# A change to a kernel

A Trainium2 kernel in raw Bass. Each change is traced through the code before it is run; then its result is given, and at the end why.

## The inputs

From the reference program:

~~~python
D_MODEL = 1024
BATCH = 1
SEQ = 256
DEPTH = 1
ATTN_HEADS = 8
ATTN_KV_GROUPS = 2
HEAD_DIM = 64
IDX_HEADS = 4
IDX_DIM = 64
TOPK_MAX = 256
Q_BLOCK = 128
NUM_BUCKETS = 32
MAX_DISTANCE = 128
HGRN_HEADS = 4
HGRN_DIM = 128
HGRN_CHUNK = 64
CONV_W = 512
CONV_K = 3
D_FF = 4 * D_MODEL
ATTN_W = ATTN_HEADS * HEAD_DIM
KV_W = ATTN_KV_GROUPS * HEAD_DIM
HGRN_W = HGRN_HEADS * HGRN_DIM
N_BRANCH = 3
EPS = 1e-6
SPLITS = (ATTN_W, KV_W, KV_W,
          IDX_HEADS * IDX_DIM, IDX_DIM, IDX_HEADS,
          HGRN_W, HGRN_W, HGRN_W, HGRN_W,
          CONV_W, CONV_W, CONV_W,
          N_BRANCH * D_MODEL)
D_IN_PROJ = sum(SPLITS)
DEPTH_2 = 2
CHUNK = 64
QBLOCK = 128
H_FOX = 8
H_CHK = 8
N_LEFT_CHUNKS = 8
BAND = (N_LEFT_CHUNKS + 1) * CHUNK
REL_CLIP = 256
N_REL = CHUNK - 1 + REL_CLIP + 1
FORGET_BIAS = 3.0
H_SB = 8
H_MLA = 8
Q_LORA = 384
KV_LORA = 256
NOPE_DIM = 64
ROPE_DIM = 32
V_DIM = 64
ROPE_THETA = 10000.0
D_FF_2 = 4 * D_MODEL
N_EVEN = (DEPTH_2 + 1) // 2
def setup_inputs(seed=0):
    out = dict(first_inputs(seed))
    for name, value in second_inputs(seed + 1).items():
        if name != "x":
            out[name + "_2"] = value
    return out
def setup_inputs(seed=0):
    import zlib
    import numpy as np
    out = dict(_drawn_inputs(seed))
    spreads = {}
    factors = {'q_norm_g': 8.0,
     'k_norm_g': 8.0,
     'hgrn_norm_g': 8.0,
     'ln_mlp_g': 3.003,
     'norm_mix_2': 2.672,
     'rel_bias_2': 4.986,
     'q_norm_2': 8.0,
     'kv_norm_2': 7.033}
    for name, (base, spread) in spreads.items():
        noise = np.random.default_rng([zlib.crc32(name.encode()), seed]).standard_normal(out[name].shape)
        drawn = base * np.exp(spread * noise) if base else spread * noise
        out[name] = __import__('jax').numpy.asarray(drawn.astype(out[name].dtype))
    for name, factor in factors.items():
        out[name] = (out[name] * factor).astype(out[name].dtype)
    return out
~~~

## The kernel

This version passes the check below. Parts that the changes do not touch are left out, as marked.

~~~python
from contextlib import ExitStack
import concourse.bass as bass
import numpy as np
from concourse import mybir
F32 = mybir.dt.float32
F32R = mybir.dt.float32r
I32 = mybir.dt.int32
ALU = mybir.AluOpType
ACT = mybir.ActivationFunctionType
AX = mybir.AxisListType
P = 128
S = 256
# ... lines 13 to 90 left out
def model(nc, stream, const, small, pos, relb, rb2, gfin, x_in, scratch, decay, out):
    with ExitStack() as ctx:
        def sb(name, shape, dt=F32):
            return ctx.enter_context(nc.sbuf_tensor(name, shape, dt))
        sems = {}
        def sem(name):
            if name not in sems:
                sems[name] = ctx.enter_context(nc.semaphore(name))
            return sems[name]
# ... lines 100 to 105 left out
        Y = [sb("y_hi", [P, 2, 4, S], F32R), sb("y_lo", [P, 2, 4, S], F32R)]
# ... lines 107 to 109 left out
        bm = sb("bm", [P, 8, 3 * P])
# ... lines 111 to 113 left out
        ps = ctx.enter_context(nc.psum_tensor("ps", [P, 8, 512], F32))
        W0, W1, W2, W3 = 4, 5, 6, 7
        at = [0]
# ... lines 117 to 123 left out
        def c3(ap, **k):
            return ap.rearrange("p (a b) -> p a b", **k)
# ... lines 126 to 150 left out
        Lb = c3(att[:, 0:1024], a=2)
        Pb = c3(att[:, 1024:2048], a=2)
# ... lines 153 to 155 left out
        PTb = c3(turned, a=2)
# ... lines 157 to 180 left out
        assert at[0] < after_kvw
# ... lines 182 to 198 left out
        sba = [c3(bm[:].rearrange("p a b -> p (a b)")[:, 768 * p:768 * p + 768], a=2) for p in range(4)]
        sbn = c3(area(768), a=2)
        assert at[0] < after_kvw, (at[0], after_kvw)
        qTm = c3(arena[:, 0:2048], a=8)
        unit_r = Y[0][:, 1, 3, 0:P]
        mask_r = Y[0][:, 1, 3, P:S]
        nsuf_r = Y[1][:, 1, 3, 0:P]
        sbn_hi, sbn_lo = [c3(y[:, 0, 0:3, :].rearrange("p a b -> p (a b)"), a=2) for y in Y]
# ... lines 207 to 218 left out
        nmx = stat[:, 84:100]
        sums = stat[:, 100:116]
# ... lines 221 to 232 left out
        mix_no = {f"u{b}{half}": 2 * i + half for i, b in enumerate(BRANCHES) for half in range(2)}
        emptied = [n for n in JOBS if JOBS[n]["kind"] in "TF" and not n.startswith("wo") and n not in by_vector
                   and n not in mix_no and n not in WIDE]
        wide_no = {(n, h): 2 * i + h for i, n in enumerate(WIDE) for h in range(2)}
# ... lines 237 to 242 left out
        for n in JOBS:
            pair_of[n] = c % 2
            c += 2 if n in WIDE else {"M": HALVES, "O": 2}.get(JOBS[n]["kind"], 1)
        la_at = [[(W2 + k // 2, (k % 2) * S) for k in range(3)], [(W2, k * S) for k in range(2)]]
        latent = [[y[:, 1, 0:3, :] for y in Y], [h[:, 0:2, :] for h in hT]]
        G_LAT = (G_CQ, G_CKV)
        def mixed_at(kt):
            return (kt + 4) % KT
        STEPS = 6
        def heads(a, n):
            h, i = divmod(n, 3)
            t = min(i, 1)
            pairs = (2 * h, 2 * h + 1) if i == 0 else (2 * h + i - 1,)
# ... lines 256 to 269 stand in the diff
            steps_ab[at] = [(2, n + 2)]
        steps_ab_v = {at: [s for s in steps_ab[at] if s not in ((1, 5), (2, -1))] for at in steps_ab}
        steps_ab_v.update({(22, 1): [(1, 5)], (24, 1): [(2, 2)], (25, 1): ()})
        steps_cd = {(24 + (n + 1) // 2, (n + 1) % 2): [(3, n)] for n in range(-1, 8)}
        SB_SCORES = {8: 0, 10: 1, 13: 2, 17: 3}
        SB_SUMS = {10: 0, 13: 1, 16: 2, 19: 3}
        SB_BANK = (W0, W2, W0, W0)
# ... lines 277 to 289 left out
        def _(sp):
# ... lines 291 to 328 left out
            sp.dma_start(bm[:, :, P:3 * P], bass.AP(decay.tensor, 0, [[0, P], [S, 8], [1, S]])).then_inc(sem("fx_all"), 16)
# ... lines 330 to 342 left out
        def _(pe):
# ... lines 344 to 365 left out
            idx = {n: i for i, (n, _) in enumerate(pairs)}
# ... lines 367 to 371 left out
            def unit(name, k, X, mid=None):
# ... lines 373 to 399 left out
                else:
                    w = j["cols"]
                    kts = range(k * j["kpu"], min((k + 1) * j["kpu"], j["nkt"]))
# ... lines 403 to 411 left out
            def first_units(i, jobs):
# ... lines 413 to 420 left out
                for kts in (range(0, KT // 2), range(KT // 2, KT)):
                    for no, (u, o, opens, wide) in enumerate(outs):
# ... lines 423 to 435 left out
                        if wide:
                            for kt in kts:
                                m = pe.matmul(o[:, 0:S], wlo[:, u % RING, kt * P:(kt + 1) * P], hT[0][:, kt, :],
                                              start=False, stop=kt == KT - 1)
                        if kts.start:
# ... lines 441 to 444 left out
            def y_of(slot):
                def f(kt, t):
                    c = slice(t * P, (t + 1) * P)
                    return Y[0][:, slot, kt, c], Y[1][:, slot, kt, c]
                return f
            def tr(o, i, n=P):
                return pe.transpose(o, i, cst[0:n, C_ID:C_ID + n])
            def turn_x(i, half):
                for b in (2 * half, 2 * half + 1):
                    for t in range(TT):
                        if b == 2 * half:
                            pe.wait_ge(sem("x_ok"), 4 * (i - 1) + TT * half + t + 1)
                        for k in (2 * b, 2 * b + 1):
                            m = tr(ps[:, W0 + b, (k % 2) * S + t * P:(k % 2) * S + (t + 1) * P],
                                   x[:, t, k * P:(k + 1) * P])
                    m.then_inc(sem("n_tr"), 1)
            def turn_mixed(half):
                pe.wait_ge(sem("mixed"), 5 + half)
                for b in (2 * half, 2 * half + 1):
                    for k in (2 * b, 2 * b + 1):
                        for t in range(TT):
                            m = tr(ps[:, W0 + b, (k % 2) * S + t * P:(k % 2) * S + (t + 1) * P],
                                   mixed[:, t, k * P:(k + 1) * P])
                    m.then_inc(sem("mx_tr"), 1)
            def first_turn():
                for t in range(TT):
                    pe.wait_ge(sem("n_x" if t else "n_x0"), 1)
                    for k in range(4):
                        m = tr(ps[:, W0 + k, t * P:(t + 1) * P], x_n[:, t, k * P:(k + 1) * P])
# ... lines 474 to 478 left out
            def second_turn():
                pe.wait_ge(sem("n_lo"), 2)
                for b in (2, 3):
                    for t in range(TT):
                        if b == 2:
                            pe.wait_ge(sem("n_x" if t else "n_x0"), 2)
                        for k in (2 * b, 2 * b + 1):
                            m = tr(ps[:, W0 + b, (k % 2) * S + t * P:(k % 2) * S + (t + 1) * P],
# ... lines 487 to 507 left out
            def att_logits(a, n, q, k):
                t, hs = heads(a, n)
                N = STEPS * a + n
                if a == 2 and n in (0, 3):
                    pe.wait_ge(sem("evac_v"), 4 + n // 3)
                if N >= 1:
                    pe.wait_ge(sem("att_nmx"), N)
                w = P * (t + 1)
                for i, (p, j, h) in enumerate(hs):
                    c = i // 2 * w
                    m = pe.matmul(ps[:, W0 + j, c:c + w], q(h, t), k(h, w), start=True, stop=True)
                m.then_inc(sem("att_qk"), 1)
            def att_turn(a, n):
                N = STEPS * a + n
                pe.wait_ge(sem("att_nrm"), N + 1)
                if n >= 1 or a == 2:
                    pe.wait_ge(sem("att_ptc"), N)
                for c in range(4):
                    m = tr(ps[:, W2, c * P:(c + 1) * P], Pb[:, n % 2, c * P:(c + 1) * P])
                m.then_inc(sem("att_tr"), 1)
            def att_values(a, n, v):
                t, hs = heads(a, n)
                N = STEPS * a + n
                pe.wait_ge(sem("att_ptc"), N + 1)
                if n in (0, 3) and N >= 1:
                    pe.wait_ge(sem("y_lo"), Y_DONE[a] + n // 3)
                for kt in range(t + 1):
                    for i, (p, j, h) in enumerate(hs):
                        c = i * (t + 1) + kt
                        at = p % 2 * S + t * P
# ... lines 538 to 543 stand in the diff
                if n >= 2:
                    att_values(a, n - 2, v)
                if 1 <= n <= STEPS:
                    att_turn(a, n - 1)
            def tok_to_feat(src):
                for b in range(2):
                    for k in (2 * b, 2 * b + 1):
                        for t in range(TT):
                            m = tr(ps[:, W0 + b, (k % 2) * S + t * P:(k % 2) * S + (t + 1) * P],
# ... lines 553 to 561 left out
            def dsa_q(h, t):
                g = slice(64 * (h // 4), 64 * (h // 4) + 64)
                return qTd[g, h % 4, t * P:(t + 1) * P]
            def dsa_k(h, w):
                return kTd[64 * (h // 4):64 * (h // 4) + 64, 0:w]
            def dsa_v(h, kt):
                return kvw[:, kt, P + 64 * (h // 4):P + 64 * (h // 4) + 64]
            def hgrn(stage, g):
                if stage == 0:
                    pe.wait_ge(sem("hg_f"), 1)
                    for i in range(2):
                        for t in range(TT):
                            c = slice(t * P, (t + 1) * P)
                            m = pe.matmul(ps[:, W0, (2 * i + t) * P:(2 * i + t + 1) * P], c3(hW, a=4)[:, 2 * g + i, c],
                                          c3(hF, a=4)[:, 2 * g + i, c], start=True, stop=True)
                    m.then_inc(sem("hg_a"), 1)
                    for t in range(TT):
                        for i in range(2):
                            m = tr(ps[:, W1, (2 * t + i) * P:(2 * t + i + 1) * P],
                                   c3(hX, a=4)[:, 2 * g + i, t * P:(t + 1) * P])
                    m.then_inc(sem("hg_kt"), 1)
                elif stage == 1:
# ... lines 584 to 589 left out
                    for i in range(2):
                        c = slice((2 * g + i) * P, (2 * g + i + 1) * P)
                        for n in range(NHB - 1):
                            t, b = divmod(n, P // HB)
                            r = slice(b * HB, (b + 1) * HB)
                            m = pe.matmul(ps[:, W0 + b, (2 * i + t) * P:(2 * i + t + 1) * P], khT[r, t, c], hin[r, t, c],
                                          start=True, stop=True)
                    m.then_inc(sem("hg_u"), 1)
                else:
                    pe.wait_ge(sem("hg_s"), 14 * g + 8)
                    for t in range(TT):
                        for i in range(2):
                            hd, c = 2 * g + i, (2 * t + i) * P
                            pe.matmul(ps[:, W3, c:c + P], hA[i][:, t, :], hin[:, t, hd * P:(hd + 1) * P],
                                      start=(t, i) == (0, 0), stop=True, skip_group_check=True)
                    for t in range(TT):
                        for i in range(2):
                            hd, c = 2 * g + i, (2 * t + i) * P
                            for b in range(P // HB):
                                n = t * (P // HB) + b
                                if n == 0:
                                    continue
                                pe.wait_ge(sem("hg_s"), 14 * g + 2 * (n - 1) + i + 1)
                                m = pe.matmul(ps[b * HB:(b + 1) * HB, W3, c:c + P],
# ... lines 614 to 622 left out
            for u, (name, k, X) in enumerate(seq):
# ... lines 624 to 636 left out
                if u == 11:
                    pe.wait_ge(sem("evac"), evac_no["iqk"] + 1)
                    for t in range(TT):
                        w = P * (t + 1)
                        for h in range(4):
                            g = slice(64 * (h % 2), 64 * (h % 2) + 64)
                            o = ps[:, (W2 if t == 0 else W0) + h % 2, (h // 2) * w:(h // 2 + 1) * w]
                            m = pe.matmul(o, iqk[g, h // 2, t * P:(t + 1) * P], iqk[g, 2, 0:w], start=True, stop=True)
                        m.then_inc(sem("idx"), 1)
                if u == 13:
                    pe.wait_ge(sem("qk_n"), 1)
                    pe.wait_ge(sem("idx_r"), 2)
                    for t in range(TT):
                        m = tr(ps[:, W0, t * P:(t + 1) * P], kvw[:, t, 0:P])
                    for j in range(4):
                        for t in range(TT):
# ... lines 653 to 662 stand in the diff
                    hgrn(stage, g)
                if u == H_FROM + 17:
                    pe.wait_ge(sem("hg_y"), 1)
                    tok_to_feat(ho)
            for name in ("wo0", "wo1"):
                for k in range(4):
# ... lines 669 to 675 left out
            def mlp(i):
                base = JOBS[f"mlp{i}"]["u0"]
                def up_first(u):
                    b = [pair_free((f"mlp{i}", 0))]
                    for kts in (range(0, KT // 2), range(KT // 2, KT)):
                        for k in range(3):
                            if kts.start == 0 and k == 1:
                                turn_x(2 * i + 1, 1)
                            if kts.start == 0 and k == 2:
# ... lines 685 to 687 left out
                            for kt in kts:
# ... lines 689 to 692 left out
                            for kt in kts:
                                m = pe.matmul(o[:, 0:S], wlo[:, slot, kt * P:(kt + 1) * P], hT[0][:, kt, :],
                                              start=False, stop=kt == KT - 1)
                            if kts.start:
# ... lines 697 to 718 left out
                def down(g, u, r=0):
                    for k in range(4):
# ... lines 721 to 724 left out
                        for t in range(TT):
                            for q in range(2):
                                kt = 2 * (k % 2) + q
                                m = three(ps[:, W0 + TT * half + t, :], y_of(g % 2)(kt, t),
# ... lines 729 to 735 left out
                def down_last(u):
                    for t in range(TT):
                        for half in range(2):
# ... lines 739 to 744 left out
                            pieces = [(ps[:, W0 + TT * half + t, :], whole, False)]
                            if half == 1 and t == 1:
                                pieces = [(ps[:, W3, left], left, False), (ps[:, 0, left], right, True)]
# ... lines 748 to 853 left out
            def sb_scores(p):
# ... lines 855 to 862 left out
                for keys, queries in ((slice(0, P), slice(0, S)), (slice(P, S), slice(P, S))):
                    at = keys.start + queries.start
# ... lines 865 to 880 left out
            def sb_values():
# ... lines 882 to 884 left out
                for p in range(4):
                    at = (p % 2) * S
# ... lines 887 to 896 left out
            def mla_turn(src, c0, parts=(0, 1)):
                for h4 in parts:
                    if c0 >= 2:
                        pe.wait_ge(sem("ml_T"), c0 + h4 - 1)
                    for h in range(4 * h4, 4 * h4 + 4):
                        for t in range(TT):
                            o = ps[0:96, W0 + 2 * h4 + (h % 4) // 2, (h % 2) * S + t * P:(h % 2) * S + (t + 1) * P]
# ... lines 904 to 907 left out
            for u, (name, k) in enumerate(seq):
                if k == 0 and name in ("uq0", "kn"):
                    pe.wait_ge(sem("la_lo"), 1 if name == "uq0" else 2)
                X = {"uq0": lat(0), "uq1": lat(0), "kn": lat(1), "vn": lat(1)}.get(name, h_all)
# ... lines 912 to 935 left out
                if u in (16, 18):
# ... lines 937 to 942 left out
                    for kt, (b, col) in enumerate(la_at[c]):
                        for t in range(TT):
                            m = tr(ps[:, b, col + t * P:col + (t + 1) * P], (cqt, ckt)[c][:, t, kt * P:(kt + 1) * P])
# ... lines 946 to 952 left out
        def _(act):
# ... lines 954 to 958 left out
            def hi(u, r=0):
# ... lines 960 to 964 left out
                act.activation(whi[:, u % RING, :], raw[:, u % RAW, :], ACT.Copy).then_inc(sem("hi_done"), 1)
            def evac(name, dst, func=ACT.Copy, scale=1.0, wait=None, rows=None):
# ... lines 967 to 984 left out
            def wide_cross(name, h):
# ... lines 986 to 989 left out
                act.activation(to, crossed_half, ACT.Copy).then_inc(sem("w_cross"), 1)
            def hi_x(i, b):
                act.wait_ge(sem("n_tr"), 4 * i + b + 1)
                for k in (2 * b, 2 * b + 1):
                    m = act.activation(hT[0][:, k, :], ps[:, W0 + b, (k % 2) * S:(k % 2 + 1) * S], ACT.Copy,
                                       scale=sml[:, GAIN[i] + k:GAIN[i] + k + 1])
                m.then_inc(sem("n_hi"), 1)
            def squares(i, half):
                for t in range(TT):
                    c = TT * half + t
                    act.wait_ge(sem("x_ok"), 4 * (i - 1) + c + 1)
                    act.activation(junk, x[:, t, half * 512:(half + 1) * 512], ACT.Square,
                                   accum_out=ss[:, c:c + 1]).then_inc(sem("n_ss"), 1)
                    act.wait_ge(sem("n_ss"), TT + 4 * (i - 1) + c + 1)
            def norm(i, half, u=UNITS):
                hi_x(i, 2 * half)
                hi_x(i, 2 * half + 1)
                hi(u)
                squares(i, half)
            def rsqrt(r, v, ready, count, signal):
# ... lines 1010 to 1028 stand in the diff
                    if n >= 2 or a == 2:
                        act.wait_ge(sem("att_pv"), N - 1)
                    act.activation(PTb[:, n % 2, :], ps[:, W2, :], ACT.Copy).then_inc(sem("att_ptc"), 1)
                if n == 5:
                    o_hi(a, 0)
# ... lines 1034 to 1043 stand in the diff
                    act.wait_ge(sem("y_tr"), 2 * no + b + 1)
                    m = act.activation(Y[0][:, slot, 2 * b:2 * b + 2, :], ps[:, W0 + b, :], ACT.Copy,
                                       scale=sml[:, G_H:G_H + 1])
                    m.then_inc(sem("y_hi"), 1)
            act.preload_act_table_set("natural_log_exp_and_others")
            for t in range(TT):
                act.wait_ge(sem(f"x_in{t}"), 16)
                act.activation(arena[:, 2048 + t * 512:2560 + t * 512], x[:, t, 0:512], ACT.Square,
                               accum_out=ss[:, t:t + 1]).then_inc(sem("n_ss"), 1)
                act.wait_ge(sem("n_ss"), t + 1)
                act.wait_ge(sem("n_v"), t + 1)
                link(act.activation(rs[:, t:t + 1], ss[:, t:t + 1], ACT.Ln, bias=nt[:, t:t + 1], scale=1.0 / D))
                act.activation(rs[:, t:t + 1], rs[:, t:t + 1], ACT.Exp, scale=-0.5).then_inc(sem("n_r"), 1)
            act.wait_ge(sem("n_rq"), 1)
            act.activation(y_end[:, 0, 0:512], x[:, 0, 0:512], ACT.Copy, scale=stat[:, 6:7]).then_inc(sem("n_x0"), 1)
            def first_hi_x(k):
                act.wait_ge(sem("n_tr" if k % 2 else "f_tr"), k // 2 + 1)
                act.activation(hT[0][:, k, :], ps[:, W0 + k, 0:S], ACT.Copy,
                               scale=sml[:, GAIN[0] + k:GAIN[0] + k + 1]).then_inc(sem("n_hi" if k % 2 else "f_hi"), 1)
            act.wait_ge(sem("ld_half"), 16)
            act.activation(whi[:, 0, 0:512], raw[:, 0, 0:512], ACT.Copy).then_inc(sem("hi_half"), 1)
            first_hi_x(0)
            act.wait_ge(sem("ld0"), 16)
            act.activation(whi[:, 0, 512:UNIT], raw[:, 0, 512:UNIT], ACT.Copy).then_inc(sem("hi_done"), 1)
# ... lines 1068 to 1071 left out
            act.activation(y_end[:, 0, 512:D], x[:, 0, 512:D], ACT.Copy, scale=stat[:, 6:7]).then_inc(sem("n_x0"), 1)
# ... lines 1073 to 1076 left out
            act.activation(t5_row, ps[0:8, 2, 0:384], ACT.Copy).then_inc(sem("t5_row"), 1)
# ... lines 1078 to 1081 left out
            L1 = {
                "aq": (qraw, ACT.Copy, 1.0, ()), "akv": (kvw, ACT.Copy, 1.0, ()), "iqk": (iqk, ACT.Copy, 1.0, ()),
                "hf": (hz, ACT.Copy, 1.0, ()), "hq": (hqf, ACT.Copy, 1.0, ()),
                "hi": (hin, ACT.Copy, 1.0, ()), "hg": (hgt, ACT.Copy, 1.0, ()),
            }
            for i, b in enumerate(BRANCHES):
                for half in range(2):
                    w = ((("bm_ok", 1),), (("mixed", 2),), ())[i]
                    L1[f"g{b}{half}"] = (gates[b][:, :, half * 512:(half + 1) * 512], ACT.Exp, -1.0, w)
            ends = {last_unit(n): n for n in L1}
            wide_ends = {JOBS[n]["u0"] + 2 * h + 1: (n, h) for n in ("cc", "ch", "cb") for h in range(2)}
            def hi_mixed(b):
                act.wait_ge(sem("mx_tr"), b + 1)
# ... lines 1095 to 1108 stand in the diff
                if u in wide_ends:
                    wide_cross(*wide_ends[u])
                if u in ends and not early:
                    evac(ends[u], *L1[ends[u]])
                    if ends[u][0] == "g":
                        g = L1[ends[u]][0]
                        act.wait_ge(sem("evac"), evac_no[ends[u]] + 1)
                        link(act.activation(g, g, ACT.Ln, bias=bias1))
                        act.activation(g, g, ACT.Exp, scale=-1.0).then_inc(sem("g_ok"), 1)
# ... lines 1118 to 1122 left out
                if u == 13:
                    act.wait_ge(sem("qk_tr"), 1)
                    act.activation(kTd, ps[:, W0, 0:S], ACT.Copy, scale=sml[:, G_K:G_K + 1])
                    act.activation(qTd, ps[:, W1:W1 + 2, :].rearrange("p a (b c) -> p (a b) c", b=2), ACT.Copy,
                                   scale=g8).then_inc(sem("qk_T"), 1)
                if u == 11:
                    for t in range(TT):
                        act.wait_ge(sem("idx"), t + 1)
                        b, w = (W2, P) if t == 0 else (W0, S)
                        act.activation((ir0 if t == 0 else ir1).rearrange("p (a b) c -> p a (b c)", a=2),
                                       ps[:, b:b + 2, 0:2 * w], ACT.Relu).then_inc(sem("idx_r"), 1)
                if u == E_FROM + 1:
                    act.wait_ge(sem("hg_e1"), 1)
                    link(act.activation(hE, hE, ACT.Exp))
                    act.activation(hE, hE, ACT.Ln, bias=bias1).then_inc(sem("hg_ln"), 1)
                if u == E_FROM + 7:
                    act.wait_ge(sem("hg_c"), 1)
                    link(act.activation(hz, hz, ACT.Exp, scale=-1.0))
                    act.activation(hF, hW, ACT.Exp, scale=-1.0)
                if u == E_FROM + 8:
                    link(act.activation(hdT, c3(hE, a=32)[:, :, HB - 1], ACT.Exp, scale=-1.0))
                    link(act.activation(hW, hW, ACT.Exp))
                if u == E_FROM + 9:
                    act.activation(hE, hE, ACT.Exp, scale=-1.0)
                    act.activation(hX, hX, ACT.Exp, scale=-1.0).then_inc(sem("hg_e2"), 1)
                for stage, g in steps_h.get(u, ()):
                    if stage == 0:
                        act.wait_ge(sem("hg_kt"), g + 1)
                        act.activation(khT[:, :, g * S:(g + 1) * S], c3(ps[:, W1, :], a=TT), ACT.Copy).then_inc(sem("hg_ktc"), 1)
                    if stage == 2:
                        act.wait_ge(sem("hg_o"), g + 1)
                        act.activation(o_all[:, :, g * S:(g + 1) * S], c3(ps[:, W3, :], a=TT), ACT.Copy)
                        for i in range(2):
                            for t in range(TT):
                                m = act.activation(up_t[:, t, i * P:(i + 1) * P], ps[:, W3, (2 * t + i) * P:(2 * t + i + 1) * P],
                                                   ACT.Square, accum_out=st20[:, 4 * t + 2 * g + i:4 * t + 2 * g + i + 1])
                        m.then_inc(sem("hg_oc"), 1)
                if u == H_FROM + 12:
                    link(act.activation(hE, hgt.rearrange("p a b -> p (a b)"), ACT.Exp, scale=-1.0))
                    link(act.activation(hE, hE, ACT.Ln, bias=bias1))
                    act.activation(hE, hE, ACT.Exp, scale=-1.0).then_inc(sem("hg_sg"), 1)
# ... lines 1164 to 1166 left out
                if u == H_FROM + 12:
                    act.wait_ge(sem("cv_y"), 1)
                    act.activation(Y[0][:, 1, :, :], cv_y, ACT.Copy).then_inc(sem("cv_hi"), 1)
# ... lines 1170 to 1177 left out
            def mlp(i):
                base = JOBS[f"mlp{i}"]["u0"]
                def up_crossed(half, u, r=0):
# ... lines 1181 to 1184 left out
                    act.activation(crossed[:, half % 2, :, :], ps[:, b:b + 2, S:2 * S],
                                   ACT.Copy).then_inc(sem("m_cross"), 1)
                def up_hi(half, r=0):
# ... lines 1188 to 1191 left out
                    act.activation(Y[0][:, g % 2, 2 * j:2 * j + 2, :], sqr[:, half % 2, :, :],
                                   ACT.Copy).then_inc(sem("m_hi"), 1)
# ... lines 1194 to 1232 left out
            for u in range(29):
# ... lines 1234 to 1244 left out
                if u == 2:
                    act.wait_ge(sem("fx_e"), 1)
                    link(act.activation(fe, fe, ACT.Exp))
                    act.activation(fe, fe, ACT.Ln, bias=bias1[0:8]).then_inc(sem("fx_ln"), 1)
# ... lines 1249 to 1260 left out
            def sb_first(p):
                for j in range(2):
                    act.wait_ge(sem("sb_m"), 2 * p + j + 1)
                    act.activation(sbt[:, j, :], sbt[:, j, :], ACT.Exp).then_inc(sem("sb_e"), 1)
                for j in range(2):
                    act.wait_ge(sem("sb_e"), 2 * p + j + 1)
                    act.activation(sbt[:, j, :], sbt[:, j, :], ACT.Ln, bias=bias1).then_inc(sem("sb_l"), 1)
            def sb_round(p):
                for j in range(2):
                    act.wait_ge(sem("sb_n"), 2 * p + j + 1)
                    act.activation(sbn_hi[:, j, :], sbn[:, j, :], ACT.Copy).then_inc(sem("sb_nh"), 1)
            def sb_second(p):
                act.wait_ge(sem("sb_r"), p + 1)
                act.activation(sba[p], ps[:, SB_BANK[p]:SB_BANK[p] + 2, 0:3 * P], ACT.Exp).then_inc(sem("sb_a"), 1)
            def sb_hi(c):
                act.wait_ge(sem("sb_v"), c + 1)
                act.activation(Y[0][:, 0, 2 * c:2 * c + 2, :], c3(ps[:, W2 + c, :], a=2), ACT.Copy).then_inc(sem("sb_hi"), 1)
            def la_squares(c):
                src = (cqt, ckt[:, :, 0:256])[c]
                act.wait_ge(sem("evac"), evac_no[("cq", "ckv")[c]] + 1)
                for t in range(TT):
                    n = src.shape[2]
                    at = 768 * c + t * n
                    m = act.activation(kfl.rearrange("p a b -> p (a b)")[:, at:at + n], src[:, t, :], ACT.Square,
                                       accum_out=st20[:, 2 * c + t:2 * c + t + 1])
# ... lines 1286 to 1292 left out
            def ml_copy(c):
# ... lines 1294 to 1296 left out
                act.activation(dst[0:96, h:h + 4, :], ps[0:96, b:b + 2, :].rearrange("p a (b c) -> p (a b) c", b=2),
                               ACT.Copy, scale=scale).then_inc(sem("ml_T"), 1)
            for u in range(n3):
                if u == 2:
# ... lines 1301 to 1303 left out
                    act.activation(mask_r, cs(C_ST), ACT.Copy).then_inc(sem("sb_c"), 1)
# ... lines 1305 to 1339 left out
            for u in range(n3 + 4, n3 + 7):
                steps(steps_cd, u, 0)
                if u == n3 + 5:
                    o_hi(3, 1)
# ... lines 1344 to 1347 left out
            for t in range(TT):
                first, last = END_AT[t], END_AT[t + 1] - 1
                for i in range(first, last + 1):
                    _, c = END_PARTS[i]
                    act.wait_ge(sem("end_x"), i + 1)
                    act.activation(junk[:, 0:c.stop - c.start], x[:, t, c], ACT.Square,
                                   accum_out=end_ss[:, i:i + 1]).then_inc(sem("end_sq"), 1)
# ... lines 1355 to 1357 left out
                link(act.activation(r, end_ss[:, last:last + 1], ACT.Ln, bias=nt[:, t:t + 1], scale=1.0 / D))
                act.activation(r, r, ACT.Exp, scale=-0.5).then_inc(sem("end_r"), 1)
# ... lines 1360 to 1362 left out
            act.activation(v, v, ACT.Copy, scale=rs[:, 1:2]).then_inc(sem("end_p"), 1)
            act.wait_ge(sem("end_q"), TT)
            act.wait_ge(sem("end_p"), 1)
            act.activation(v, v, ACT.Copy, scale=stat[:, 7:8]).then_inc(sem("y_last"), 1)
# ... lines 1367 to 1374 left out
        def _(dve):
# ... lines 1376 to 1398 left out
            def lo_x(i, b):
                dve.wait_ge(sem("n_hi"), 4 * i + b + 1)
                for k in (2 * b, 2 * b + 1):
                    m = dve.scalar_tensor_tensor(hT[1][:, k, :], ps[:, W0 + b, (k % 2) * S:(k % 2 + 1) * S],
# ... lines 1403 to 1437 left out
            def keep_rsB(i):
                dve.wait_ge(sem("rsB_ps"), i)
                link(dve.tensor_copy(rsB, ps[:, W3, 0:S]))
            def att_step(a, n, bias):
                if not 0 <= n < STEPS:
                    return
# ... lines 1444 to 1455 stand in the diff
                dve.tensor_scalar(nmx[:, c:c + len(hs)], mx[:, c:c + len(hs)], -1.0, None,
                                  ALU.mult).then_inc(sem("att_nmx"), 1)
            def att_scale(a, n):
                N = STEPS * a + n
                t, hs = heads(a, n)
                w = P * (t + 1)
                c = mx_at(n)
                dve.wait_ge(sem("att_exp"), N + 1)
                link(dve.reciprocal(rsum[:, c:c + len(hs)], sums[:, c:c + len(hs)]))
                for i in range(len(hs)):
                    p = Pb[:, n % 2, i * w:(i + 1) * w]
                    m = dve.tensor_scalar(p, p, rsum[:, c + i:c + i + 1], None, ALU.mult)
                m.then_inc(sem("att_nrm"), 1)
# ... lines 1469 to 1475 stand in the diff
                if n == 5:
                    o_lo(a, 0)
                if 1 <= n <= STEPS:
                    att_scale(a, n - 1)
            def y_lo(no, slot):
                for b in range(2):
                    dve.wait_ge(sem("y_hi"), 2 * no + b + 1)
                    m = dve.scalar_tensor_tensor(Y[1][:, slot, 2 * b:2 * b + 2, :], c3(ps[:, W0 + b, :], a=2),
                                                 sml[:, G_H:G_H + 1], Y[0][:, slot, 2 * b:2 * b + 2, :].bitcast(F32),
# ... lines 1485 to 1512 left out
            def first_lo_x(k):
                dve.wait_ge(sem("n_hi" if k % 2 else "f_hi"), k // 2 + 1)
                dve.scalar_tensor_tensor(hT[1][:, k, :], ps[:, W0 + k, 0:S], sml[:, GAIN[0] + k:GAIN[0] + k + 1],
# ... lines 1516 to 1553 left out
            def mix(no):
                half = no % 2
                m = mixed[:, :, half * 512:(half + 1) * 512]
                b = BRANCHES[no // 2]
# ... lines 1558 to 1560 left out
                dve.wait_ge(sem("g_ok"), 2 * (no // 2) + half + 1)
                dve.wait_ge(sem("used"), last_unit(name) + 1)
                if no < 2:
                    dve.tensor_tensor(m, up, g, ALU.mult).then_inc(sem("mixed"), 1)
                else:
                    if no > 2:
                        dve.wait_ge(sem("mixed"), no)
                    dve.tensor_tensor(up_t, up, g, ALU.mult).then_inc(sem("up_ok"), 1)
                    dve.wait_ge(sem("up_ok"), no - 1)
                    dve.tensor_tensor(m, m, up_t, ALU.add).then_inc(sem("mixed"), 1)
            def lo_mixed(b):
                dve.wait_ge(sem("mx_hi"), b + 1)
                at = mixed_at(2 * b)
                dve.tensor_tensor(Y8[1][:, at:at + 2, :], c3(ps[:, W0 + b, :], a=2),
                                  Y8[0][:, at:at + 2, :].bitcast(F32), ALU.subtract).then_inc(sem("mx_lo"), 1)
            def turned_keys(t, n):
                return t[:, :, n - 1::-1] if n == t.shape[2] else t[:, :, 0:n][:, :, ::-1]
# ... lines 1578 to 1587 stand in the diff
                    lo_mixed(0)
                    lo_mixed(1)
                if not E_FROM <= u < E_FROM + 12:
                    lo(u + LEAD)
                if u == 7:
                    dve.wait_ge(sem("evac"), evac_no["akv"] + 1)
                    link(dve.tensor_tensor(hE, flat(qraw), flat(qraw), ALU.mult))
# ... lines 1595 to 1626 left out
                if u == 22:
                    dve.wait_ge(sem("hank"), 16)
                    dve.tensor_tensor(bm[:, :, 0:P], turned_keys(Hank, P),
                                      imask[:, 0:P].unsqueeze(1).to_broadcast([P, 8, P]), ALU.add)
                    dve.tensor_tensor(bm[:, :, P:3 * P], turned_keys(Hank, S),
# ... lines 1632 to 1634 left out
                if u == H_FROM - 4:
                    dve.wait_ge(sem("att_tr"), STEPS)
# ... lines 1637 to 1674 left out
                for stage, g in steps_h.get(u, ()):
                    if stage == 0:
# ... lines 1677 to 1679 left out
                        for i in range(2):
                            for t in range(TT):
                                m = dve.copy_predicated(hA[i][:, t, :], cs(C_BD).bitcast(I32),
                                                        ps[:, W0, (2 * i + t) * P:(2 * i + t + 1) * P])
                        m.then_inc(sem("hg_am"), 1)
                    if stage == 1:
                        dve.wait_ge(sem("hg_u"), g + 1)
                        for n in range(7):
                            for i in range(2):
                                at = (2 * i + n // 4) * P
                                src = ps[:, W0 + n % 4, at:at + P]
# ... lines 1691 to 1817 left out
            for u in range(29):
# ... lines 1819 to 1850 left out
                if u == 8:
                    dve.wait_ge(sem("fx_cn"), 1)
                    dve.tensor_copy(cnq, ps[:, W0, 0:16]).then_inc(sem("fx_q"), 1)
# ... lines 1854 to 1905 left out
            def sb_split(c):
                dve.wait_ge(sem("sb_hi"), c + 1)
                dve.tensor_tensor(Y[1][:, 0, 2 * c:2 * c + 2, :], c3(ps[:, W2 + c, :], a=2),
                                  Y[0][:, 0, 2 * c:2 * c + 2, :].bitcast(F32), ALU.subtract).then_inc(sem("sb_lo"), 1)
# ... lines 1910 to 2148 left out
~~~

## The check

Each version is built for the chip and then run in the instruction-level simulator with its race detector on. The run must end, and the outputs must be finite and agree with the reference within bounds. A version can fail by a data race, a semaphore race, a deadlock, NaN or inf, wrong values, a read of memory that it has not written, or a refusal by the build. The simulator fills memory that was never written with NaN and refuses most reads of bytes that still belong to an earlier tile.

## Change 1, to the kernel above

~~~diff
--- before.py
+++ after.py
@@ -256,14 +256,15 @@
             return t, [(p, j, p + 4 * j if a == 0 else 2 * p + j) for p in pairs for j in range(2)]
         def mx_at(n):
             return (0, 4, 6, 8, 12, 14)[n]
+        def o_bank(a, half):
+            return W3 - half if a == 0 else W3
         Y_SLOT = (0, 0, 1, 1)
         Y_DONE = (0, 6, 8, 10)
         A_FROM, E_FROM, H_FROM = 26, 34, 48
         CONV_AT = (H_FROM + 2, H_FROM + 3, H_FROM + 7, H_FROM + 8)
         steps_h = {H_FROM: ((0, 0),), H_FROM + 1: ((1, 0),), H_FROM + 5: ((2, 0), (0, 1)), H_FROM + 6: ((1, 1),),
                    H_FROM + 10: ((2, 1),)}
-        steps_a = {A_FROM + 3 * n // 2: n for n in range(8)}
-        steps_a[A_FROM - 1] = -1
+        turns_a = {25: 0, 28: 1, 29: 2, 32: 3, 33: 4, 35: 5, 36: 6}
         steps_ab = {(17 + n, 1): [(1, n)] for n in range(-1, 5)}
         steps_ab.update({(23, 0): [(1, 5), (2, -1)], (23, 1): [(1, 6), (2, 0)], (24, 0): [(1, 7), (2, 1)]})
         for n, at in enumerate(((25, 1), (26, 0), (26, 1), (27, 0), (27, 1), (28, 0))):
@@ -538,6 +539,43 @@
                         m = pe.matmul(ps[64 * j:64 * j + 64, W3, at:at + P], v(h, kt),
                                       PTb[:, n % 2, c * P:(c + 1) * P], start=kt == 0, stop=kt == t)
                 m.then_inc(sem("att_pv"), 1)
+            def pair_logits(a, d, q, k):
+                if d >= 1:
+                    pe.wait_ge(sem("att_ptc"), STEPS * a + 2 * d)
+                for n in (2 * d, 2 * d + 1):
+                    t, hs = heads(a, n)
+                    w = P * (t + 1)
+                    for i, (p, j, h) in enumerate(hs):
+                        c = n % 2 * S + i // 2 * w
+                        m = pe.matmul(ps[:, W0 + j, c:c + w], q(h, t), k(h, w), start=True, stop=True)
+                    m.then_inc(sem("att_qk"), 1)
+            def pair_turn(a, d):
+                pe.wait_ge(sem("att_nmx"), STEPS * a + 2 * d + 2)
+                for i in range(2):
+                    pe.wait_ge(sem("att_nrm"), STEPS * a + 2 * d + i + 1)
+                    for c in range(4):
+                        m = tr(ps[:, W0 + i, c * P:(c + 1) * P], Pb[:, i, c * P:(c + 1) * P])
+                    m.then_inc(sem("att_tr"), 1)
+            def pair_values(a, d, v):
+                for n in (2 * d, 2 * d + 1):
+                    t, hs = heads(a, n)
+                    pe.wait_ge(sem("att_ptc"), STEPS * a + n + 1)
+                    for kt in range(t + 1):
+                        for i, (p, j, h) in enumerate(hs):
+                            c = i * (t + 1) + kt
+                            at = p % 2 * S + t * P
+                            m = pe.matmul(ps[64 * j:64 * j + 64, W3 - n // 3, at:at + P], v(h, kt),
+                                          PTb[:, n % 2, c * P:(c + 1) * P], start=kt == 0, stop=kt == t)
+                    m.then_inc(sem("att_pv"), 1)
+            def pair_step(a, no, q, k, v):
+                d = no // 2
+                if no % 2:
+                    pair_turn(a, d)
+                    return
+                if d < STEPS // 2:
+                    pair_logits(a, d, q, k)
+                if d >= 1:
+                    pair_values(a, d - 1, v)
             def att_step(a, n, q, k, v):
                 if n < STEPS - 1:
                     att_logits(a, n + 1, q, k)
@@ -653,10 +691,10 @@
                             m = tr(ps[:, W1 + j // 2, (j % 2) * S + t * P:(j % 2) * S + (t + 1) * P],
                                    qraw[:, t, j * P:(j + 1) * P])
                     m.then_inc(sem("qk_tr"), 1)
-                if u in steps_a:
-                    if u == A_FROM - 1:
+                if u in turns_a:
+                    if turns_a[u] == 0:
                         pe.wait_ge(sem("qk_T"), 1)
-                    att_step(0, steps_a[u], dsa_q, dsa_k, dsa_v)
+                    pair_step(0, turns_a[u], dsa_q, dsa_k, dsa_v)
                 if u == H_FROM + 1:
                     pe.wait_ge(sem("y_lo"), 2)
                 for stage, g in steps_h.get(u, ()):
@@ -1010,19 +1048,29 @@
                 act.wait_ge(sem(ready), count)
                 link(act.activation(r, v, ACT.Ln))
                 act.activation(r, r, ACT.Exp, scale=-0.5).then_inc(sem(signal), 1)
+            def att_exps(a, n):
+                N = STEPS * a + n
+                t, hs = heads(a, n)
+                w = P * (t + 1)
+                act.wait_ge(sem("att_nmx"), N + 1)
+                if n >= 2 or a == 2:
+                    act.wait_ge(sem("att_tr"), N - 1)
+                for i in range(len(hs)):
+                    c = mx_at(n) + i
+                    m = act.activation(Pb[:, n % 2, i * w:(i + 1) * w], Lb[:, n % 2, i * w:(i + 1) * w], ACT.Exp,
+                                       bias=nmx[:, c:c + 1], accum_out=sums[:, c:c + 1])
+                m.then_inc(sem("att_exp"), 1)
+            def pair_step(a, no):
+                d = no // 2
+                for n in (2 * d, 2 * d + 1) if d < STEPS // 2 else ():
+                    if no % 2 == 0:
+                        att_exps(a, n)
+                        continue
+                    act.wait_ge(sem("att_tr"), STEPS * a + n + 1)
+                    if n >= 2:
+                        act.wait_ge(sem("att_pv"), STEPS * a + n - 1)
+                    act.activation(PTb[:, n % 2, :], ps[:, W0 + n % 2, :], ACT.Copy).then_inc(sem("att_ptc"), 1)
             def att_step(a, n):
-                def exps(n):
-                    N = STEPS * a + n
-                    t, hs = heads(a, n)
-                    w = P * (t + 1)
-                    act.wait_ge(sem("att_nmx"), N + 1)
-                    if n >= 2 or a == 2:
-                        act.wait_ge(sem("att_tr"), N - 1)
-                    for i in range(len(hs)):
-                        c = mx_at(n) + i
-                        m = act.activation(Pb[:, n % 2, i * w:(i + 1) * w], Lb[:, n % 2, i * w:(i + 1) * w], ACT.Exp,
-                                           bias=nmx[:, c:c + 1], accum_out=sums[:, c:c + 1])
-                    m.then_inc(sem("att_exp"), 1)
                 def copy(n):
                     N = STEPS * a + n
                     act.wait_ge(sem("att_tr"), N + 1)
@@ -1034,10 +1082,10 @@
                 if n >= 2:
                     copy(n - 2)
                 if 0 <= n < STEPS:
-                    exps(n)
+                    att_exps(a, n)
             def o_hi(a, half):
                 act.wait_ge(sem("att_pv"), STEPS * a + 3 * half + 3)
-                act.activation(Y[0][:, Y_SLOT[a], 2 * half:2 * half + 2, :], c3(ps[:, W3, :], a=2),
+                act.activation(Y[0][:, Y_SLOT[a], 2 * half:2 * half + 2, :], c3(ps[:, o_bank(a, half), :], a=2),
                                ACT.Copy).then_inc(sem("o_hi"), 1)
             def y_hi(no, slot):
                 for b in range(2):
@@ -1095,14 +1143,16 @@
                 at = mixed_at(2 * b)
                 act.activation(Y8[0][:, at:at + 2, :], ps[:, W0 + b, :], ACT.Copy).then_inc(sem("mx_hi"), 1)
             for u in range(JOBS["wo0"]["u0"]):
-                if u == A_FROM + 11:
+                if u == 35:
+                    o_hi(0, 0)
+                if u == 37:
                     o_hi(0, 1)
                 early = u in (last_unit("aq"), last_unit("akv"))
                 if early:
                     evac(ends[u], *L1[ends[u]])
                 hi(u + LEAD)
-                if u in steps_a:
-                    att_step(0, steps_a[u])
+                if u - 1 in turns_a:
+                    pair_step(0, turns_a[u - 1])
                 if u == MIX_LAST:
                     hi_mixed(0)
                     hi_mixed(1)
@@ -1444,12 +1494,14 @@
                 t, hs = heads(a, n)
                 N = STEPS * a + n
                 w = P * (t + 1)
-                dve.wait_ge(sem("att_qk"), N + 1)
+                dve.wait_ge(sem("att_qk"), N + 2 - n % 2 if a == 0 else N + 1)
                 if n >= 2 or a == 2:
                     dve.wait_ge(sem("att_exp"), N - 1)
                 c = mx_at(n)
                 for i, (p, j, h) in enumerate(hs):
                     at = i // 2 * w
+                    if a == 0:
+                        at += n % 2 * S
                     m = dve.tensor_tensor_reduce(Lb[:, n % 2, i * w:(i + 1) * w], ps[:, W0 + j, at:at + w],
                                                  bias(h, t), 1.0, -3e38, ALU.add, ALU.max, mx[:, c + i:c + i + 1])
                 link(m)
@@ -1469,7 +1521,7 @@
             def o_lo(a, half):
                 dve.wait_ge(sem("o_hi"), 2 * a + half + 1)
                 kts = slice(2 * half, 2 * half + 2)
-                dve.tensor_tensor(Y[1][:, Y_SLOT[a], kts, :], c3(ps[:, W3, :], a=2),
+                dve.tensor_tensor(Y[1][:, Y_SLOT[a], kts, :], c3(ps[:, o_bank(a, half), :], a=2),
                                   Y[0][:, Y_SLOT[a], kts, :].bitcast(F32), ALU.subtract).then_inc(sem("y_lo"), 1)
             def att_slot(a, n, bias):
                 att_step(a, n, bias)
@@ -1578,10 +1630,16 @@
             c32 = c3(hE, a=32)
             wide_ends = {JOBS[n]["u0"] + 2 * h + 1: (n, h) for n in ("cc", "ch", "cb") for h in range(2)}
             for u in range(JOBS["wo0"]["u0"]):
-                if u == A_FROM + 11:
+                if u == 36:
+                    o_lo(0, 0)
+                if u == 37:
                     o_lo(0, 1)
-                if u in steps_a:
-                    att_slot(0, steps_a[u], lambda h, t: bm[:, h, 0:P] if t == 0 else bm[:, h, P:3 * P])
+                if turns_a.get(u - 1, 1) % 2 == 0:
+                    for n in (turns_a[u - 1], turns_a[u - 1] + 1):
+                        att_step(0, n, lambda h, t: bm[:, h, 0:P] if t == 0 else bm[:, h, P:3 * P])
+                if turns_a.get(u - 2, 6) in (0, 2, 4):
+                    for n in (turns_a[u - 2], turns_a[u - 2] + 1):
+                        att_scale(0, n)
                 if u == 72:
                     mix(4)
                 if u == MIX_LAST:
~~~

### Trace

1. Hunks in order.
 - Builder scope: adds `o_bank` (W3 or W2 for a=0) and replaces `steps_a` with `turns_a = {25: 0, 28: 1, 29: 2, 32: 3, 33: 4, 35: 5, 36: 6}`.
 - PE: adds `pair_logits`, `pair_turn`, `pair_values` and `pair_step`, which touch banks W0 to W3 and att_qk, att_tr, att_pv.
 - PE loop: calls `pair_step(0, ...)`.
 - ACT: lifts `exps` out as `att_exps`, adds a `pair_step`, and makes `o_hi` read `o_bank`.
 - ACT loop: `o_hi(0, 0)` at 35, `o_hi(0, 1)` at 37, and pair steps one unit after PE.
 - DVE `att_step`: a different att_qk wait and a column offset of `n % 2 * S`. `o_lo` reads `o_bank`.
 - DVE loop: steps at PE's unit plus 1, scales at plus 2, `o_lo` at 36 and 37.

2. Do the loops visit every n once?
 - PE: u=25 logits 0,1; 28 turn 0,1; 29 logits 2,3 and values 0,1; 32 turn 2,3; 33 logits 4,5 and values 2,3; 35 turn 4,5; 36 (no=6, d=3) values 4,5 only.
 - ACT: 26, 30, 34 exps; 29, 33, 36 copies; at 37 d=3 gives the empty tuple.
 - DVE: `turns_a.get(u - 1, 1) % 2 == 0` holds at 26, 30, 34 and 37. At 37 n is 6 and 7, and `if not 0 <= n < STEPS: return` drops both. Scales run at 27, 31, 35; the default 6 is outside (0, 2, 4).
 Six increments each of att_qk, att_nmx, att_exp, att_nrm, att_tr, att_ptc and att_pv result, so later waits based on 6·a keep their counts.

3. Do two steps fit in one bank pair? For n=0, t=0, w=128, with two pairs: columns 0 and 128. For n=1, t=1, w=256, one pair: column 256. For n=2: column 0, width 256; n=3: 256 and 384; n=4: 0; n=5: 256. Each bank is exactly 512 fp32 and no two overlap. DVE's `at = i // 2 * w` plus `n % 2 * S` gives the same columns. Each product is one `start=True, stop=True` matmul, so clearing the bank's written-bits loses no data, as the Trainium skill's PSUM page states (bits, not data).

4. Could DVE read W0 for n=0 while PE still writes n=1 there? `dve.wait_ge(sem("att_qk"), N + 2 - n % 2 if a == 0 else N + 1)` gives 2 for n=0, 2 for n=1, then 4, 4, 6, 6. DVE starts only after both steps have landed. For a≠0 the old N+1 remains.

5. Could the turn overwrite logits in W0 and W1 still being read? `pair_turn` waits att_nmx ≥ 2d+2, incremented after `link(m)` and the negation, so both steps' reads are over. Its att_nrm waits are 2d+1 and 2d+2. It transposes `Pb[:, i, ...]`, and i equals n%2. Four blocks cover len(hs)·w = 512 columns in every step.

6. Could the next logits overwrite transposes not yet copied? `pair_logits` waits att_ptc ≥ 2 at d=1 and ≥ 4 at d=2, so both copies are done. While ACT copies W0, PE may turn into W1: another bank, hence no collision under the skill's PSUM page. At d=0 the wait is qk_T ≥ 1, attached to ACT's last read of W1:W1+2, issued after its W0 read on the FIFO ACT queue. The wait for the later instruction does not by itself name the W0 read's completion, but the older code wrote W0 at the same unit behind the same wait, and the queue is FIFO with completion of the later op counted.

7. SBUF slots.
 - Lb: DVE n=2 waits att_exp ≥ 1, n=3 ≥ 2, n=5 ≥ 4.
 - Pb: `att_exps` n=2 waits att_tr ≥ 1, n=5 ≥ 4.
 - PTb: copy n waits att_pv ≥ n-1, that is 1, 2, 3, 4.
 - mx, nmx and sums use distinct columns from (0, 4, 6, 8, 12, 14), so running two steps together shares none.
 Every reuse is ordered.

8. The values: the removed wait is y_lo ≥ 1 before n=3, which protected W3 from half 1. Now `W3 - n // 3` sends n=0..2 to W3 and n=3..5 to W2, and `o_bank(0, half)` reads W3 then W2. Is `o_hi(0, 0)` early? It waits att_pv ≥ 3, which `pair_values` step n=2 at u=33 raises. While it reads W3, PE may write n=3 into W2, a different bank. `o_hi(0, 1)` waits att_pv ≥ 6. `o_lo` waits o_hi 1 and then 2. Accumulation: for t=1, the two heads write partitions 0-63 and 64-127, separate quadrants, so `start` on one leaves the other's bits alone, and each kt pair adds within its own group.

9. Is W2 free from u=33 and free again in time? Printed earlier users are idx (drained by idx_r) and qk_tr (drained by qk_T). Printed later users: hgrn stage 0 at u=48 writes W0 and W1, last read by copies 4 and 5, which PE already awaited with att_ptc ≥ 6 at u=36. Stage 1 writes W0..W3 after `pe.wait_ge(sem("y_lo"), 2)`, which covers DVE's final reads of W3 and W2. CONV_AT starts at 50. Unprinted users between 36 and 49 cannot be inspected.

10. Deadlock walk. DVE 26 needs PE 25; ACT 26 needs DVE 26; DVE 27 needs ACT 26; PE 28 needs DVE 27; ACT 29 needs PE 28; PE 29 needs ACT 29, whose printed earlier work is `hi(29 + LEAD)`. The replaced PE code also waited on ACT and DVE of its own unit. At the end: ACT 34 exps, DVE 35 scale, PE 35 turn, ACT 36 copies, PE 36 values, ACT 37 `o_hi(0, 1)`, DVE 37 `o_lo`. ACT 35 `o_hi(0, 0)` precedes DVE 36 `o_lo(0, 0)`. ACT at 35 then waits hg_e1; DVE 35's scale needs only ACT 34, so the edge runs forward. No cycle in the printed lines.

11. Could the one-unit delay meet E_FROM=34 writers? DVE's last att_step now runs at the top of iteration 34, before that iteration's later body, having waited att_qk 6, so PE's reads of qTd and kTd are over. Its last scale stays at 35, also at the top, after att_exp 6. The DVE wait att_tr ≥ 6 at u=44 still means all turns are done. The E-stage buffer aliases are left out.

12. Names: `att_exps` is defined before ACT's `att_step` uses it; `o_bank` is in the enclosing scope; PE and DVE touch PSUM legally. The riskiest new access is the half-1 accumulation in W2, closed by y_lo ≥ 2 before stage 1 and by `o_bank` on both readers. No fault follows from the printed lines, so the forecast is a pass, with residual doubt over unprinted W2 users and aliases.

Verdict before the run: it passes the check (chance of passing: 81 in 100).

### Result

The version passed the check. It also gave the right result on a Trainium2 chip.

## Why change 1 passed

A near version failed with a data race:

~~~text
PsumBankConflict: PSUM bank conflict (core 0): DVE READ(ps) and the earlier PE WRITE(ps) both use PSUM bank 4, partitions 0-31, and nothing orders them: the earlier instruction is PE instruction #528 and engine DVE is only synchronized with PE instructions through #527.
Prior Instruction I-868 :  PE Matmult out=[dt.float32@ps_set+2304:[[4096, 128], [1, 256]]] in=[dt.float32@arena_set+18440:[[20744, 64], [1, 256]], dt.float32@arena_set+17544:[[20744, 64], [1, 128]]] start_tensor_calc=True stop_tensor_calc=True tile_size=(64, 128) tile_position=(0, 0) 
[cut]
~~~

From that version to this one:

~~~diff
--- before.py
+++ after.py
@@ -1495,5 +1495,5 @@
                 N = STEPS * a + n
                 w = P * (t + 1)
-                dve.wait_ge(sem("att_qk"), N + 1)
+                dve.wait_ge(sem("att_qk"), N + 2 - n % 2 if a == 0 else N + 1)
                 if n >= 2 or a == 2:
                     dve.wait_ge(sem("att_exp"), N - 1)
~~~

It could most easily have broken where DVE reads the logits. `pair_logits` issues two steps back to back into the same banks: even n at column 0, odd n at `n % 2 * S`, with no PE wait between them. Disjoint columns do not help, because the Trainium skill's PSUM page forbids two engines on one bank and quadrant at once, even in disjoint columns.

`dve.wait_ge(sem("att_qk"), N + 2 - n % 2 if a == 0 else N + 1)` gives 2, 2, 4, 4, 6, 6, so DVE reads only after both steps have landed.

The near version waited for N + 1. Its message names a PE write into bank 4 (W0) at ps+2304, column 256 of that bank, 256 wide. Among the pair steps, only an odd one with t=1 (n=1 or n=5) writes that; likely n=1, against DVE's read for n=0. DVE was ordered only through #527, likely the last matmul of n=0, one before #528.

The other pair hazards close: turns wait for att_nmx 2d+2, the next logits for att_ptc 2d, and the two output halves use W3 and W2, which `o_bank` also reads. y_lo ≥ 2 guards both before hgrn stage 1. The chip run also gave the right result.

The trace in hindsight. Step 4 decided it: it asked whether DVE could read W0 for n=0 while PE still writes n=1, and computed the waits 2, 2, 4, 4, 6, 6. That is the edge the near version lacked. No step's conclusion is false, but step 9's list of printed earlier W2 users is incomplete: `first_turn` and `second_turn` also write that bank. Step 9 left the W2 users between units 36 and 49 open and step 11 the E-stage buffer aliases, both on left-out lines; the pass settles these doubts for the simulator, and the chip run gave right values. Step 6 rests partly on the older code's use of the same qk_T wait, backed by ScalarE's strict FIFO queue on the skill page; the pass agrees with it.

To carry over. When two producer steps are put back to back in different columns of one PSUM bank, check that the reader's wait counts the last step sharing the bank, not just its own; disjoint columns do not separate PE and DVE.
